# A change to a kernel

A Trainium2 kernel in Tile for eight cores. Each change is traced through the code before it is run; then its result is given, and at the end why.

## The inputs

From the reference program:

~~~python
D_MODEL = 1024
BATCH = 1
SEQ = 256
DEPTH = 2
N_MIXERS = 2
N_CONV_LAYERS = (DEPTH + 1) // 2
N_POOL_LAYERS = DEPTH // 2
CONV_WIDTH = 3
POOL_WINDOWS = (2, 4, 8, 16)
N_POOL_GROUPS = len(POOL_WINDOWS)
POOL_GROUP_W = D_MODEL // N_POOL_GROUPS
N_KEYS = 128
N_EXPERTS = N_KEYS * N_KEYS
PEER_HEADS = 8
PEER_TOPK = 16
D_QUERY = 256
D_HALF = D_QUERY // 2
TOK_CHUNK = 128
N_MOD = 6
EPS = 1e-6
kernel_name = "hybrid_shortconv_pool_peer_adaln"
_drawn_inputs = setup_float32
def setup_float32(seed: int = 0) -> dict:
    key = jax.random.key(0)
    ks = jax.random.split(key, 20)
    D = D_MODEL
    nrm = lambda k, shape, s: jax.random.normal(k, shape, jnp.float32) * s
    inv = D ** -0.5
    return {
        "x": nrm(ks[0], (BATCH, SEQ, D), 1.0),
        "c": nrm(ks[1], (BATCH, D), 1.0),
        "norm1_g": 1.0 + nrm(ks[2], (DEPTH, D), 0.05),
        "norm2_g": 1.0 + nrm(ks[3], (DEPTH, D), 0.05),
        "w_mod": nrm(ks[4], (DEPTH, D, N_MOD * D), 0.5 * inv),
        "b_mod": nrm(ks[5], (DEPTH, N_MOD * D), 0.02),
        "conv_w_in": nrm(ks[6], (N_CONV_LAYERS, D, 3 * D), inv),
        "conv_w": nrm(ks[7], (N_CONV_LAYERS, CONV_WIDTH, D), CONV_WIDTH ** -0.5),
        "conv_w_out": nrm(ks[8], (N_CONV_LAYERS, D, D), inv),
        "pool_w_in": nrm(ks[9], (N_POOL_LAYERS, D, D), inv),
        "pool_w_grp": nrm(ks[10], (N_POOL_LAYERS, N_POOL_GROUPS, POOL_GROUP_W, POOL_GROUP_W), POOL_GROUP_W ** -0.5),
        "pool_scale": 1.0 + nrm(ks[11], (N_POOL_LAYERS, D), 0.1),
        "pool_w_out": nrm(ks[12], (N_POOL_LAYERS, D, D), inv),
        "peer_w_q": nrm(ks[13], (DEPTH, D, PEER_HEADS * D_QUERY), inv),
        "peer_k1": nrm(ks[14], (DEPTH, N_KEYS, D_HALF), D_HALF ** -0.5),
        "peer_k2": nrm(ks[15], (DEPTH, N_KEYS, D_HALF), D_HALF ** -0.5),
        "peer_u": nrm(ks[16], (DEPTH, N_EXPERTS, D), inv),
        "peer_v": nrm(ks[17], (DEPTH, N_EXPERTS, D), 0.5),
        "final_g": 1.0 + nrm(ks[18], (D,), 0.05),
    }
def setup_float32(seed=0):
    import zlib
    import numpy as np
    out = dict(_drawn_inputs(seed))
    spreads = {}
    factors = {}
    for name, (base, spread) in spreads.items():
        noise = np.random.default_rng([zlib.crc32(name.encode()), seed]).standard_normal(out[name].shape)
        drawn = base * np.exp(spread * noise) if base else spread * noise
        out[name] = __import__('jax').numpy.asarray(drawn.astype(out[name].dtype))
    for name, factor in factors.items():
        out[name] = (out[name] * factor).astype(out[name].dtype)
    return out
def setup_inputs():
    return {k: jnp.asarray(v).astype(jnp.bfloat16) for k, v in setup_float32(0).items()}
~~~

## The kernel

This version passes the check below. Parts that the changes do not touch are left out, as marked.

~~~python
import contextlib
import ml_dtypes
import numpy as np
import concourse.bass as bass
from concourse import mybir
BF = mybir.dt.bfloat16
F32 = mybir.dt.float32
I32 = mybir.dt.int32
ACT = mybir.ActivationFunctionType
OP = mybir.AluOpType
AX = mybir.AxisListType
ENG = mybir.EngineType
GROUPS = [list(range(8))]
ALL = ("core_a", "core_b", "hbm")
EPS = 1e-6
WINDOWS = (2, 4, 8, 16)
IN_FLIGHT = 3
BLOCKS = ((0, 2, 16), (2, 8, 5), (8, 16, 1))
NCAND = sum((hi - lo) * n for lo, hi, n in BLOCKS)
def input_shard_spec():
    return {
        "conv_w": (None, None, ALL),
# ... lines 23 to 29 left out
def kernel(tc, ins, outs):
# ... lines 31 to 40 left out
    with contextlib.ExitStack() as es:
        W = es.enter_context(tc.sbuf_pool(name="w", bufs=1))
        PU = es.enter_context(tc.psum_pool(name="pu", bufs=2))
        PT = es.enter_context(tc.psum_pool(name="pt", bufs=2))
        PV = es.enter_context(tc.psum_pool(name="pv", bufs=2))
        PS = es.enter_context(tc.psum_pool(name="ps", bufs=2))
        es.enter_context(tc.manual_schedule())
        def T(shape, dt, name, tag=None, bufs=1):
            return W.tile(shape, dt, name=name, tag=tag or name, bufs=bufs)
        loads = []
        def dep(a, b):
            tc.add_manual_dep(a.ins, b.ins.name, mybir.DependencyInfo(mybir.DependencyClass.Sync, mybir.DependencyReason.DATA), reason="throttle")
        def load(dst, src, after=None):
            i = nc.sync.dma_start(out=dst, in_=src)
            if len(loads) >= 6:
                dep(i, loads[-IN_FLIGHT])
            if after is not None:
                dep(i, after)
            loads.append(i)
            return i
        warm = T([128, 1], F32, "warm")
        nc.vector.memset(warm[:], 0.0)
        rowa = T([104, 128], BF, "rowa")
        nc.scalar.dma_start(out=rowa[96:104, :], in_=ins["c"][:, :].rearrange("o (k p) -> (o k) p", p=128))
        nc.scalar.dma_start(out=rowa[0:96, :], in_=ins["b_mod"][:, :].rearrange("l (k p) -> (l k) p", p=128))
        xin = T([128, 2, 1024], BF, "xin", tag="grecv0")
        x_src = ins["x"][0, :, :].rearrange("(i p) d -> p i d", p=128)
        wm_src = [ins["w_mod"][l, :, :].rearrange("(k p) n -> p k n", p=128) for l in range(2)]
        wma = T([128, 8, 256], BF, "wma", tag="wp")
        nc.scalar.activation(warm[:], warm[:], ACT.Tanh)
        load(xin[:, 0, :], x_src[:, 0, :])
        for k in range(0, 8, 4):
            wma_in = load(wma[:, k:k + 4, :], wm_src[0][:, k:k + 4, bass.ds(pid * 256, 256)])
        load(xin[:, 1, :], x_src[:, 1, :])
        rowb = T([51, 128], BF, "rowb")
        ident = T([128, 128], BF, "ident")
# ... lines 77 to 100 left out
        def gather(every, mine, pattern="R p f -> S p R f"):
            with tc.collective(replica_groups=GROUPS, shared_outs=[every[:]], sems=1) as cc:
                (recv,) = cc.sems
                inc = cc.remote_dma_broadcast_einops(every[:], mine[:], remote_sem=recv, repeat=pattern)
                cc.wait_inc(recv, inc, acquire=[every[:]])
        def alltoall(dst, src, pattern="R p S f -> S p R f"):
            with tc.collective(replica_groups=GROUPS, shared_outs=[dst[:]], sems=1) as cc:
                (recv,) = cc.sems
                inc = cc.remote_dma_broadcast_einops(dst[:], src[:], remote_sem=recv, rearrange=pattern)
                cc.wait_inc(recv, inc, acquire=[dst[:]])
        eps = T([128, 1], F32, "eps")
        nc.vector.memset(eps[:], EPS)
        def table(func):
            nc.scalar.activation(warm[:], warm[:], func)
        def rsqrt(dst, src):
            nc.scalar.activation(dst, src, ACT.Sqrt, scale=1.0 / 1024, bias=eps[:])
            nc.vector.reciprocal(dst, dst)
        def spin(n):
            scratch = PV.tile([128, 512], F32, name="scratch", tag="pv")
            for _ in range(n):
                nc.tensor.matmul(scratch[:, 0:384], ones[:], spun[:], start=True, stop=True)
        spin(10)
        pca = PS.tile([128, 104], BF, name="pca", tag="s")
        nc.tensor.transpose(pca[:], rowa[:], ident[0:104, 0:104])
        ca = T([128, 104], F32, "ca")
        nc.vector.tensor_copy(ca[:], pca[:])
        th = T([128, 8], F32, "th")
        nc.scalar.activation(th[:], ca[:, 96:104], ACT.Tanh, scale=0.5)
        nc.vector.tensor_scalar(th[:], th[:], 0.5, 0.5, op0=OP.mult, op1=OP.add)
        cact = T([128, 8], BF, "cact")
        nc.vector.tensor_tensor(cact[:], th[:], ca[:, 96:104], OP.mult)
        def gemv(wm, n, name):
            ps = PS.tile([128, n], F32, name="pmod", tag="s")
            for j in range(n):
                for k in range(8):
                    nc.tensor.matmul(ps[:, j:j + 1], wm[:, k, j * 128:(j + 1) * 128], cact[:, k:k + 1], start=k == 0, stop=k == 7)
            mine = T([128, n], F32, f"mm_{name}")
            every = T([128, 8, n], F32, f"me_{name}")
            return ps, mine, every
        def gemv_all(wm, n, name):
            ps, mine, every = gemv(wm, n, name)
            nc.vector.tensor_copy(mine[:], ps[:])
            gather(every, mine)
            return every
        mod0a = gemv(wma, 2, "0a")
        table(ACT.Sqrt)
        ssum = T([128, 2], F32, "ssum")
        xn = T([128, 2, 1024], BF, "xn", tag="gsend0")
        junk = T([128, 2, 1024], BF, "junk", tag="hT")
        rst = T([128, 2], F32, "rst")
        nc.scalar.activation(junk[:, 1, :], xin[:, 1, :], ACT.Square, accum_out=ssum[:, 1:2])
        nc.vector.scalar_tensor_tensor(junk[:, 0, :], xin[:, 0, :], 1.0, xin[:, 0, :], op0=OP.mult, op1=OP.mult, accum_out=ssum[:, 0:1])
        mod0a_sent = nc.vector.tensor_copy(mod0a[1][:], mod0a[0][:])
        gather(mod0a[2], mod0a[1])
        for i in range(2):
            rsqrt(rst[:, i:i + 1], ssum[:, i:i + 1])
            nc.vector.tensor_scalar(xn[:, i, :], xin[:, i, :], rst[:, i:i + 1], None, op0=OP.mult)
        mod0a = mod0a[2]
        spin(8)
        cwin = T([128, 3, 8, 128], BF, "cwin", tag="act")
        cw_src = ins["conv_w_in"][0, :, :].rearrange("(k p) n -> p k n", p=128)
        for n, q in enumerate((2, 1, 0)):
            load(cwin[:, q, :, :], cw_src[:, :, bass.ds(pid * 128 + 1024 * q, 128)], after=mod0a_sent if n == 1 else None)
        wmb = T([128, 8, 512], BF, "wmb", tag="wm")
        for k in range(0, 8, 2):
            load(wmb[:, k:k + 2, :], wm_src[0][:, k:k + 2, bass.ds(pid * 512 + 2048, 512)])
        cwo = T([128, 8, 128], BF, "cwo", tag="pwo")
# ... lines 168 to 170 left out
        def load_q(l):
            wq = T([128, 8, 256], BF, f"wq{l}", tag="wq")
            kin = T([128, 2, 128], BF, f"kin{l}", tag="kin")
            src = ins["peer_w_q"][l, :, :].rearrange("(k p) n -> p k n", p=128)
            load(kin[:, 0, :], ins["peer_k1"][l, :, :])
            load(kin[:, 1, :], ins["peer_k2"][l, :, :])
            for k in range(0, 8, 4):
                load(wq[:, k:k + 4, :], src[:, k:k + 4, :])
            return wq, kin
        uT = [T([128, 16, 8, 128], BF, f"uT{l}") for l in range(2)]
        vv = [None, None]
        un = [[], []]
        def load_u(l, n):
            un[l].append(T([128, 1024], BF, "un", bufs=5))
            load(un[l][n][:], ins["peer_u"][l, n * 128:(n + 1) * 128, :])
        def load_v(l, n):
            if n == 0:
                vv[l] = T([128, 16, 1024], BF, f"vv{l}", tag="vv")
            load(vv[l][:, n, :], ins["peer_v"][l, n * 128:(n + 1) * 128, :])
        def flip(l, n, eng="act"):
            pt = PT.tile([128, 8, 128], BF, name="pt", tag="pt")
            for k in range(8):
                nc.tensor.transpose(pt[:, k, :], un[l][n][:, k * 128:(k + 1) * 128], ident[:])
            if eng == "act":
                nc.scalar.copy(uT[l][:, n], pt[:])
            else:
                nc.vector.tensor_copy(uT[l][:, n], pt[:])
        q0 = load_q(0)
        for n in range(6):
            load_u(0, n)
        for n in range(6, 16):
            load_u(0, n)
            load_v(0, n - 6)
        for n in range(10, 16):
            load_v(0, n)
        def scale_col(dst, m, g0):
            nc.vector.tensor_scalar(dst, m, 1.0, None, op0=OP.add)
            nc.vector.tensor_tensor(dst, dst, cb[:, g0:g0 + 8], OP.mult)
        pcb = PS.tile([128, 51], BF, name="pcb", tag="s")
        nc.tensor.transpose(pcb[:], rowb[:], ident[0:51, 0:51])
        cb = T([128, 51], F32, "cb")
        nc.vector.tensor_copy(cb[:], pcb[:])
        ma = T([128, 16], F32, "ma")
        nc.vector.tensor_tensor(ma[:], mod0a[:].rearrange("p r j -> p (r j)"), ca[:, 0:16], OP.add)
        A0 = T([128, 8], F32, "A0")
        scale_col(A0[:], ma[:, 8:16], 0)
        h0 = T([128, 8, 256], BF, "h0", tag="grecv1")
        for q in range(2):
            pt = PT.tile([128, 4, 256], BF, name="pt", tag="pt")
            for k in range(4):
                for i in range(2):
                    nc.tensor.transpose(pt[:, k, i * 128:(i + 1) * 128], xn[:, i, (4 * q + k) * 128:(4 * q + k + 1) * 128], ident[:])
            for k in range(4):
                kk = 4 * q + k
                if kk not in (1, 4, 6):
                    nc.vector.tensor_scalar(h0[:, kk, :], pt[:, k, :], A0[:, kk:kk + 1], ma[:, kk:kk + 1], op0=OP.mult, op1=OP.add)
                else:
                    nc.scalar.activation(h0[:, kk, :], pt[:, k, :], ACT.Identity, scale=A0[:, kk:kk + 1], bias=ma[:, kk:kk + 1])
        pb = PV.tile([128, 256], F32, name="pb", tag="pv")
        pc = PU.tile([128, 256], F32, name="pc", tag="u")
        pu0 = PU.tile([128, 256], F32, name="pu0", tag="u")
        for k in range(8):
            for q, dst in ((2, pu0), (1, pc)):
                nc.tensor.matmul(dst[:], cwin[:, q, k, :], h0[:, k, :], start=k == 0, stop=k == 7)
        for k in range(8):
            nc.tensor.matmul(pb[:], cwin[:, 0, k, :], h0[:, k, :], start=k == 0, stop=k == 7)
        cg = T([128, 256], F32, "cg", tag="f0")
        nc.scalar.copy(cg[:], pc[:])
        v = T([128, 272], F32, "v", tag="f1")
        nc.vector.memset(v[:, 0:2], 0.0)
        nc.vector.tensor_tensor(v[:, 2:258], cg[:], pu0[:], OP.mult)
        cv = T([128, 272], F32, "cv", tag="f2")
        nc.vector.tensor_scalar(cv[:, 0:256], v[:, 0:256], cb[:, 48:49], None, op0=OP.mult)
        nc.vector.scalar_tensor_tensor(cv[:, 0:256], v[:, 1:257], cb[:, 49:50], cv[:, 0:256], op0=OP.mult, op1=OP.add)
        nc.vector.scalar_tensor_tensor(cv[:, 0:256], v[:, 2:258], cb[:, 50:51], cv[:, 0:256], op0=OP.mult, op1=OP.add)
        mod0b = gemv_all(wmb, 4, "0b")
        gs = T([128, 256], BF, "gs")
        nc.vector.tensor_tensor(gs[:], cv[:, 0:256], pb[:], OP.mult)
        ga = T([128, 8, 256], BF, "ga", tag="gsend1")
        gather(ga, gs)
        px = PS.tile([128, 8, 32], BF, name="px", tag="s")
        for k in range(8):
            nc.tensor.transpose(px[:, k, :], xown_in[:, k * 128:(k + 1) * 128], ident[0:32, 0:32])
        xr = T([128, 8, 32], F32, "xr")
        nc.scalar.copy(xr[:], px[:])
        spin(8)
        def bc(col, n):
            return col.unsqueeze(2).to_broadcast([128, 8, n])
        def add_gated(y, gate, x):
            n = x.shape[-1]
            tmp = T([128, 8, n], F32, "addg", tag=f"addg{n}")
            nc.vector.tensor_tensor(tmp[:], y, bc(gate, n), OP.mult)
            nc.vector.tensor_tensor(x, x, tmp[:], OP.add)
        def columns_out(w, a, gate, l, fill=None, mods=None):
            py = PU.tile([128, 256], F32, name="py", tag="u")
            for k in range(8):
                nc.tensor.matmul(py[:], w[:, k, :], a[:, k, :], start=k == 0, stop=k == 7)
            ys = T([128, 8, 32], BF, f"ys{l}", tag="ys")
            nc.vector.tensor_copy(ys[:], py[:].rearrange("p (r t) -> p r t", r=8))
            yr = T([128, 8, 32], BF, f"yr{l}", tag="yr")
            alltoall(yr, ys)
            if mods:
                mods()
            if fill:
                fill()
            add_gated(yr[:], gate(), xr[:])
        def normed(dst, a, b):
            table(ACT.Sqrt)
            xa = T([128, 8, 32], F32, "xa")
            nc.gpsimd.tensor_tensor(xa[:], xr[:], bc(a, 32), OP.mult)
            sq = T([128, 8, 32], BF, "sq")
            nc.scalar.activation(sq[:], xr[:], ACT.Square)
            ps = PS.tile([128, 32], F32, name="pn", tag="s")
            for k in range(8):
                nc.tensor.matmul(ps[:], ones[:], sq[:, k, :], start=k == 0, stop=k == 7)
            r = T([128, 32], F32, "rstd")
            rsqrt(r[:], ps[:])
            rb = r[:].unsqueeze(1).to_broadcast([128, 8, 32])
            if b is None:
                nc.vector.tensor_tensor(dst, xa[:], rb, OP.mult)
            else:
                nc.vector.tensor_tensor(xa[:], xa[:], rb, OP.mult)
                nc.vector.tensor_tensor(dst, xa[:], bc(b, 32), OP.add)
        def fold_keys(l, wq, kin):
            pk = PS.tile([128, 2, 128], BF, name="pk", tag="s")
            for s in range(2):
                nc.tensor.transpose(pk[:, s, :], kin[:, s, :], ident[:])
            kT = T([128, 2, 128], BF, f"kT{l}", tag="kT")
            nc.scalar.copy(kT[:], pk[:])
            wp = T([128, 8, 2, 128], BF, f"wp{l}", tag="wp")
            wqT = []
            for s in range(2):
                wqT.append(T([128, 8, 128], BF, f"wqT{l}{s}", tag=("po0", "grecv1")[s]))
                pq = PT.tile([128, 8, 128], BF, name="pq", tag="pt")
# ... lines 305 to 308 left out
            for s in range(2):
                for h in range(2):
                    pw = PT.tile([128, 4, 128], F32, name="pw", tag="pt")
# ... lines 312 to 315 left out
        class Half:
            def __init__(self, l, i):
                self.l, self.i = l, i
            def R(self, shape, dt, name):
                return T(shape, dt, f"{name}{self.l}{self.i}", tag=f"{name}{self.i}")
            def scores(self, hT, wp):
                self.ps = PS.tile([128, 2, 128], F32, name="sc", tag="s")
                for k in range(8):
                    nc.tensor.matmul(self.ps[:], hT[:].rearrange("p r (j i) k -> p i (r j) k", i=2)[:, self.i, :, k], wp[:, k], start=k == 0, stop=k == 7)
            def top_keys(self):
                R = self.R
                sp = R([128, 2, 128], I32, "sp")
                nc.vector.scalar_tensor_tensor(sp[:], self.ps[:].bitcast(I32), -128, idx_n[:], op0=OP.bitwise_and, op1=OP.bitwise_or)
                spf = sp[:].bitcast(F32)
                v16 = self.v16 = R([128, 2, 16], F32, "v16")
                tmp = R([128, 2, 128], F32, "tmp")
                for s in range(2):
                    nc.vector.max(v16[:, s, 0:8], spf[:, s, :])
                for s in range(2):
                    nc.vector.match_replace(tmp[:, s, :], v16[:, s, 0:8], spf[:, s, :], -3.0e38)
                for s in range(2):
                    nc.vector.max(v16[:, s, 8:16], tmp[:, s, :])
            def top_pairs(self):
                R, v16 = self.R, self.v16
                cand = R([128, NCAND], F32, "cand")
                off = 0
                for lo, hi, n in BLOCKS:
                    m = (hi - lo) * n
                    nc.vector.tensor_tensor(cand[:, off:off + m].rearrange("p (a b) -> p a b", b=n),
                                            v16[:, 0, lo:hi].unsqueeze(2).to_broadcast([128, hi - lo, n]),
                                            v16[:, 1, 0:n].unsqueeze(1).to_broadcast([128, hi - lo, n]), OP.add)
                    off += m
                cp = R([128, NCAND], I32, "cp")
                nc.vector.scalar_tensor_tensor(cp[:], cand[:].bitcast(I32), -256, idx_c[:], op0=OP.bitwise_and, op1=OP.bitwise_or)
                cpf = cp[:].bitcast(F32)
                s16 = self.s16 = R([128, 16], F32, "s16")
                ctmp = R([128, NCAND], F32, "ctmp")
                nc.vector.max(s16[:, 0:8], cpf)
                nc.vector.match_replace(ctmp[:], s16[:, 0:8], cpf, -3.0e38)
                ii = R([128, 2, 16], I32, "ii")
                nc.vector.tensor_scalar(ii[:], v16[:].bitcast(I32), 127, None, op0=OP.bitwise_and)
                nc.vector.max(s16[:, 8:16], ctmp[:])
                self.idx = R([128, 2, 16], BF, "idx")
                nc.vector.tensor_copy(self.idx[:], ii[:])
                dd = R([128, 16], F32, "dd")
                nc.vector.tensor_scalar(dd[:], s16[:], s16[:, 0:1], 0.5, op0=OP.subtract, op1=OP.mult)
                self.tt = R([128, 16], F32, "tt")
                nc.scalar.activation(self.tt[:], dd[:], ACT.Tanh)
            def choices(self):
                R, s16, tt = self.R, self.s16, self.tt
                ab = R([128, 2, 16], I32, "ab")
                nc.vector.tensor_scalar(ab[:, 0, :], s16[:].bitcast(I32), 255, 4, op0=OP.bitwise_and, op1=OP.logical_shift_right)
                nc.vector.tensor_scalar(ab[:, 1, :], s16[:].bitcast(I32), 15, None, op0=OP.bitwise_and)
                oh = R([128, 2, 16, 16], BF, "oh")
                for s in range(2):
# ... lines 371 to 389 left out
            def listed(self):
                pl = PS.tile([128, 3, 16], F32, name="pl", tag="s")
                for q in range(3):
                    nc.tensor.matmul(pl[:, q, :], self.tk[:, :, :, q].rearrange("j h k -> j (h k)"), ident[0:16, 0:16], start=True, stop=True)
                self.sel = T([128, 3, 16], BF, "sel", tag=f"sel{self.i}")
                nc.vector.tensor_copy(self.sel[:], pl[:])
                self.gsend = T([128, 8, 16, 16], BF, "gsend", tag=f"gsend{self.i}")
            def one_hots(self, c):
                def cols8(q):
                    return self.sel[:, q, 8 * c:8 * c + 8].unsqueeze(1).to_broadcast([128, 128, 8])
                oa = T([128, 128, 8], BF, "oa", bufs=2)
                ob = T([128, 128, 8], BF, "ob", bufs=2)
                nc.vector.tensor_tensor(oa[:], iota_r[:], cols8(0), OP.is_equal)
                nc.vector.tensor_tensor(ob[:], iota_r[:], cols8(1), OP.is_equal)
                nc.vector.tensor_tensor(oa[:], oa[:], cols8(2), OP.mult)
                self.oab = oa, ob
            def gates(self, c):
                oa, ob = self.oab
                for q in range(2):
                    pg = PT.tile([128, 4, 128], F32, name="pg", tag="pt")
                    for j in range(4):
                        nc.tensor.matmul(pg[:, j, :], ob[:, :, 4 * q + j], oa[:, :, 4 * q + j], start=True, stop=True)
                    jj = 8 * c + 4 * q
                    nc.scalar.copy(self.gsend[:, :, :, jj:jj + 4], pg[:].rearrange("p j (s e) -> p s e j", s=8))
                if c == 1:
                    self.grecv = T([128, 8, 16, 16], BF, f"grecv{self.l}{self.i}", tag=f"grecv{self.i}")
                    alltoall(self.grecv, self.gsend, "R p S e j -> S p R e j")
            def gated(self, act, q):
                if q == 0:
                    self.a = T([128, 16, 8, 16], BF, f"am{self.l}{self.i}", tag=f"gsend{self.i}")
                    self.po = T([128, 8, 8, 16], BF, f"po{self.l}{self.i}", tag=f"po{self.i}")
                av = act[:].rearrange("p e i (r j) -> p e i r j", r=8)[:, :, self.i]
                gv = self.grecv[:].rearrange("p r e j -> p e r j")
                e = 4 * q
                nc.vector.tensor_tensor(self.a[:, e:e + 4], av[:, e:e + 4], gv[:, e:e + 4], OP.mult)
            def values(self, d):
                l, i = self.l, self.i
                if d % 4 == 0:
                    self.pv = PV.tile([128, 4, 8, 16], F32, name="pv", tag="pv")
# ... lines 429 to 435 left out
            def collect(self, gate):
                pr = PS.tile([128, 8, 16], F32, name="pr", tag="s")
                for r in range(8):
                    nc.tensor.matmul(pr[:], ident[:], self.rv[:, r], start=r == 0, stop=r == 7)
                add_gated(pr[:], gate, xr[:].rearrange("p k (j i) -> p i k j", i=2)[:, self.i])
        def peer(l, wp, a2, b2, g2, flips, places, in_values, tail, before, in_values0={}):
            hm = T([128, 32, 8], BF, f"hm{l}", tag="hm")
            normed(hm[:].rearrange("p t k -> p k t"), a2, b2)
            hT = T([128, 8, 32, 8], BF, f"hT{l}", tag="hT")
            gather(hT, hm, "R p t k -> S p R t k")
            for f in before:
                f()
            table(ACT.Gelu)
            h = [Half(l, i) for i in range(2)]
            for i in range(2):
                h[i].scores(hT, wp)
            act = T([128, 16, 2, 128], BF, f"act{l}", tag="act")
            hv = hT[:].rearrange("p r (j i) k -> p i (r j) k", i=2)
            steps = {
                "keys": lambda i: h[i].top_keys(), "pairs": lambda i: h[i].top_pairs(), "choices": lambda i: h[i].choices(), "listed": lambda i: h[i].listed(),
                "hot0": lambda i: h[i].one_hots(0), "hot1": lambda i: h[i].one_hots(1), "gates0": lambda i: h[i].gates(0), "gates1": lambda i: h[i].gates(1),
                "gated": lambda i: [h[i].gated(act, q) for q in range(4)],
                "gated012": lambda i: [h[i].gated(act, q) for q in range(3)], "gated3": lambda i: h[i].gated(act, 3),
            }
            pu = None
            n = 0
            for e in range(16):
                if e in flips:
                    for x in flips[e]:
                        flip(l, x)
                if e % 2 == 0:
                    pu = PU.tile([128, 2, 256], F32, name="pu", tag="u")
                for k in range(8):
                    nc.tensor.matmul(pu[:, e % 2, :], uT[l][:, e, k, :], hv[:, :, :, k], start=k == 0, stop=k == 7)
                if e % 2 == 1:
                    nc.scalar.activation(act[:, e - 1:e + 1].rearrange("p e i t -> p e (i t)"), pu[:], ACT.Gelu)
                while n < len(places) and places[n][0] <= e:
                    steps[places[n][1]](places[n][2])
                    n += 1
            for d in range(8):
                while n < len(places) and places[n][0] <= 16 + d:
                    steps[places[n][1]](places[n][2])
                    n += 1
                h[0].values(d)
                if d in in_values0:
                    in_values0[d]()
            for q in range(4):
                h[1].gated(act, q)
            for d in range(8):
                h[1].values(d)
                if d == 3:
                    h[0].collect(g2)
                if d in in_values:
                    in_values[d]()
            for f in tail:
                f()
            h[1].collect(g2)
        later = {}
        def layer1_loads():
            wm1 = later["wm1"] = T([128, 8, 768], BF, "wm1", tag="wm")
            for k in range(8):
                load(wm1[:, k:k + 1, :], wm_src[1][:, k:k + 1, bass.ds(pid * 768, 768)])
            pwo = later["pwo"] = T([128, 8, 128], BF, "pwo")
            load(pwo[:], ins["pool_w_out"][0, :, :].rearrange("(k p) n -> p k n", p=128))
            pwi = later["pwi"] = T([128, 8, 128], BF, "pwi")
            load(pwi[:], ins["pool_w_in"][0, :, :].rearrange("(k p) n -> p k n", p=128))
            bm = later["band"] = T([128, 2, 256], BF, "bm")
            load(bm[:], band_dram[bass.ds(pid, 1), :, :, :].rearrange("o p i n -> (o p) i n"))
            later["q1"] = load_q(1)
            for n in range(5):
                load_u(1, n)
        def layer1_loads2():
            grp = later["grp"] = T([128, 4, 2, 256], BF, "grp", tag="gsend0")
            load(grp[:], ins["pool_w_grp"][0, :, :, :].rearrange("g (i p) o -> p g i o", p=128))
            for n in range(5, 16):
                load_u(1, n)
        def layer1_mods():
            later["every"] = gemv_all(later["wm1"], 6, "1")
        def layer1_mods2():
            every = later["every"]
            m1 = later["m1"] = T([128, 48], F32, "m1")
            nc.vector.tensor_tensor(m1[:], every[:].rearrange("p r j -> p (r j)"), ca[:, 48:96], OP.add)
            A1 = later["A1"] = T([128, 2, 8], F32, "A1")
            scale_col(A1[:, 0, :], m1[:, 8:16], 8)
            scale_col(A1[:, 1, :], m1[:, 32:40], 24)
        def layer1_scale():
            pwo = later["pwo"]
            for k in range(8):
                nc.scalar.activation(pwo[:, k, :], pwo[:, k, :], ACT.Copy, scale=cb[:, 40 + k:41 + k])
        def layer1_group(hh, eng):
            if hh == 0:
                later["gT"] = T([128, 8, 2, 128], BF, "gT", tag="grecv0")
            pg = PT.tile([128, 8, 128], BF, name="pgt", tag="pt")
            for x in range(8):
                gi, o = 4 * hh + x // 2, x % 2
                nc.tensor.transpose(pg[:, x, :], later["grp"][:, gi // 2, gi % 2, o * 128:(o + 1) * 128], ident[:])
            dst = later["gT"][:, 4 * hh:4 * hh + 4].rearrange("p a o n -> p (a o) n")
            if eng == "act":
                nc.scalar.copy(dst, pg[:])
            else:
                nc.vector.tensor_copy(dst, pg[:])
        def layer1_fold():
            pwo, gT = later["pwo"], later["gT"]
            mcol = later["mcol"] = T([128, 8, 128], BF, "mcol", tag="rv0")
            for hh in range(2):
                pm = PT.tile([128, 4, 128], F32, name="pm", tag="pt")
# ... lines 542 to 545 left out
                nc.scalar.copy(mcol[:, 4 * hh:4 * hh + 4, :], pm[:])
        def layer1_keys(part):
            if part == 0:
                later["fold"] = fold_keys(1, *later["q1"])
            for _ in range(2):
                later["wp1"] = next(later["fold"])
        fold = fold_keys(0, *q0)
        def conv_fill():
            next(fold)
            later["wp0"] = next(fold)
        mb = T([128, 32], F32, "mb")
        A02 = T([128, 8], F32, "A02")
        def mods0b():
            nc.vector.tensor_tensor(mb[:], mod0b[:].rearrange("p r j -> p (r j)"), ca[:, 16:48], OP.add)
            scale_col(A02[:], mb[:, 16:24], 16)
        columns_out(cwo, ga, lambda: mb[:, 0:8], 0, fill=conv_fill, mods=mods0b)
        layer1_loads()
        peer(0, later["wp0"], A02[:], mb[:, 8:16], mb[:, 24:32],
             flips={e: [e + 3] for e in range(0, 13)},
             places=[(0, "keys", 0), (0, "pairs", 0), (1, "choices", 0), (2, "keys", 1), (2, "pairs", 1), (4, "choices", 1), (6, "listed", 0), (6, "hot0", 0),
                     (8, "gates0", 0), (8, "hot1", 0), (9, "gates1", 0), (9, "listed", 1), (9, "hot0", 1), (11, "gates0", 1), (11, "hot1", 1), (12, "gates1", 1), (15, "gated", 0)],
             in_values0={5: layer1_scale}, in_values={0: layer1_loads2},
             tail=[layer1_mods, lambda: flip(1, 0, "dve"), lambda: layer1_group(0, "dve"), lambda: flip(1, 1, "dve"), lambda: layer1_group(1, "act")],
             before=[lambda: next(fold), lambda: flip(0, 0, "dve"), lambda: next(fold), lambda: flip(0, 1, "dve"), lambda: flip(0, 2, "dve")])
        for n in range(16):
            load_v(1, n)
        layer1_mods2()
        m1, A1 = later["m1"], later["A1"]
        h1 = T([128, 32, 8], BF, "h1", tag="hm")
        normed(h1[:].rearrange("p t k -> p k t"), A1[:, 0, :], m1[:, 0:8])
        hA = T([128, 8, 32, 8], BF, "hA", tag="hT")
        gather(hA, h1, "R p t k -> S p R t k")
        layer1_fold()
        for n in range(2, 4):
            flip(1, n, "dve" if n % 2 else "act")
        pup = PU.tile([128, 2, 128], F32, name="pup", tag="u")
        hAv = hA[:].rearrange("p r t k -> p (r t) k")
        for i in range(2):
            for k in range(8):
                nc.tensor.matmul(pup[:, i, :], hAv[:, i * 128:(i + 1) * 128, k], later["pwi"][:, k, :], start=k == 0, stop=k == 7)
        up = T([128, 2, 128], BF, "up", tag="f2")
        nc.vector.tensor_copy(up[:], pup[:])
        ppl = PU.tile([128, 256], F32, name="ppl", tag="u")
        for i in range(2):
            nc.tensor.matmul(ppl[:], up[:, i, :], later["band"][:, i, :], start=i == 0, stop=i == 1)
        pooled = T([128, 256], BF, "pooled", tag="gs")
        nc.vector.tensor_copy(pooled[:], ppl[:])
        pa = T([128, 8, 256], BF, "pa", tag="gsend1")
        gather(pa, pooled)
        layer1_keys(0)
        for n in range(4, 6):
            flip(1, n, "dve" if n % 2 else "act")
        columns_out(later["mcol"], pa, lambda: m1[:, 16:24], 1, fill=lambda: [layer1_keys(1), flip(1, 6)])
        peer(1, later["wp1"], A1[:, 1, :], m1[:, 24:32], m1[:, 40:48],
             flips={n: [n + 12] for n in range(4)},
             places=[(0, "keys", 0), (0, "pairs", 0), (1, "choices", 0), (2, "keys", 1), (2, "pairs", 1), (4, "choices", 1), (8, "listed", 0), (8, "hot0", 0),
                     (10, "gates0", 0), (10, "hot1", 0), (12, "gates1", 0), (12, "listed", 1), (12, "hot0", 1), (15, "gates0", 1), (15, "hot1", 1), (15, "gated", 0), (16, "gates1", 1)],
             in_values={}, tail=[], before=[(lambda n=n: flip(1, n, "dve" if n % 2 else "act")) for n in range(7, 12)])
        fin = T([128, 8, 32], BF, "fin")
        normed(fin[:], cb[:, 32:40], None)
        pf = PS.tile([128, 256], BF, name="pf", tag="s")
        for k in range(8):
# ... lines 608 to 617 left out
~~~

## The check

Each version is built for the chip and then run in the instruction-level simulator with its race detector on. The run must end, and the outputs must be finite and agree with the reference within bounds. A version can fail by a data race, a semaphore race, a deadlock, NaN or inf, wrong values, a read of memory that it has not written, or a refusal by the build. The simulator fills memory that was never written with NaN and refuses most reads of bytes that still belong to an earlier tile. Tile gives a tile its slot at its first write; tiles of one tag take their slots in the order in which the code first writes them, while other ready work may be reordered; a deadlock over slots is found when the kernel is built. The race detector takes semaphore waits and drains, with what follows from them, as order. Queue order serves between TensorE's matmuls and transposes, except in the row-tile case below; on another engine it does not order a compute instruction's write after an earlier compute instruction's read, whatever the distance. It also counts as data races, when nothing orders them, two engines on one PSUM bank and 32-partition quadrant, reads included; two matmuls from different row tiles of one tiling mode into one bank and quadrant; and two Pool instructions in which different Q7 cores both read or both write the same 16 partitions, the cores being counted from each operand's start partition. A wait on an engine's compute instruction covers its earlier compute instructions. Most reads of SBUF or PSUM bytes last written under another tensor's name are refused, padding included.

## Change 1, to the kernel above

~~~diff
--- before.py
+++ after.py
@@ -61,8 +61,8 @@
         warm = T([128, 1], F32, "warm")
         nc.vector.memset(warm[:], 0.0)
         rowa = T([104, 128], BF, "rowa")
-        nc.scalar.dma_start(out=rowa[96:104, :], in_=ins["c"][:, :].rearrange("o (k p) -> (o k) p", p=128))
-        nc.scalar.dma_start(out=rowa[0:96, :], in_=ins["b_mod"][:, :].rearrange("l (k p) -> (l k) p", p=128))
+        nc.sync.dma_start(out=rowa[96:104, :], in_=ins["c"][:, :].rearrange("o (k p) -> (o k) p", p=128))
+        nc.sync.dma_start(out=rowa[0:96, :], in_=ins["b_mod"][:, :].rearrange("l (k p) -> (l k) p", p=128))
         xin = T([128, 2, 1024], BF, "xin", tag="grecv0")
         x_src = ins["x"][0, :, :].rearrange("(i p) d -> p i d", p=128)
         wm_src = [ins["w_mod"][l, :, :].rearrange("(k p) n -> p k n", p=128) for l in range(2)]
@@ -119,7 +119,7 @@
             scratch = PV.tile([128, 512], F32, name="scratch", tag="pv")
             for _ in range(n):
                 nc.tensor.matmul(scratch[:, 0:384], ones[:], spun[:], start=True, stop=True)
-        spin(10)
+        spin(4)
         pca = PS.tile([128, 104], BF, name="pca", tag="s")
         nc.tensor.transpose(pca[:], rowa[:], ident[0:104, 0:104])
         ca = T([128, 104], F32, "ca")
@@ -144,17 +144,21 @@
             return every
         mod0a = gemv(wma, 2, "0a")
         table(ACT.Sqrt)
-        ssum = T([128, 2], F32, "ssum")
+        spin(3)
+        ssum = T([128, 3], F32, "ssum")
         xn = T([128, 2, 1024], BF, "xn", tag="gsend0")
         junk = T([128, 2, 1024], BF, "junk", tag="hT")
         rst = T([128, 2], F32, "rst")
-        nc.scalar.activation(junk[:, 1, :], xin[:, 1, :], ACT.Square, accum_out=ssum[:, 1:2])
         nc.vector.scalar_tensor_tensor(junk[:, 0, :], xin[:, 0, :], 1.0, xin[:, 0, :], op0=OP.mult, op1=OP.mult, accum_out=ssum[:, 0:1])
+        rsqrt(rst[:, 0:1], ssum[:, 0:1])
+        nc.scalar.activation(junk[:, 1, 512:1024], xin[:, 1, 512:1024], ACT.Square, accum_out=ssum[:, 2:3])
+        nc.vector.tensor_scalar(xn[:, 0, :], xin[:, 0, :], rst[:, 0:1], None, op0=OP.mult)
         mod0a_sent = nc.vector.tensor_copy(mod0a[1][:], mod0a[0][:])
         gather(mod0a[2], mod0a[1])
-        for i in range(2):
-            rsqrt(rst[:, i:i + 1], ssum[:, i:i + 1])
-            nc.vector.tensor_scalar(xn[:, i, :], xin[:, i, :], rst[:, i:i + 1], None, op0=OP.mult)
+        nc.vector.scalar_tensor_tensor(junk[:, 1, 0:512], xin[:, 1, 0:512], 1.0, xin[:, 1, 0:512], op0=OP.mult, op1=OP.mult, accum_out=ssum[:, 1:2])
+        nc.vector.tensor_tensor(ssum[:, 1:2], ssum[:, 1:2], ssum[:, 2:3], OP.add)
+        rsqrt(rst[:, 1:2], ssum[:, 1:2])
+        nc.vector.tensor_scalar(xn[:, 1, :], xin[:, 1, :], rst[:, 1:2], None, op0=OP.mult)
         mod0a = mod0a[2]
         spin(8)
         cwin = T([128, 3, 8, 128], BF, "cwin", tag="act")
@@ -177,32 +181,36 @@
             for k in range(0, 8, 4):
                 load(wq[:, k:k + 4, :], src[:, k:k + 4, :])
             return wq, kin
-        uT = [T([128, 16, 8, 128], BF, f"uT{l}") for l in range(2)]
+        uT = [[], []]
         vv = [None, None]
         un = [[], []]
-        def load_u(l, n):
-            un[l].append(T([128, 1024], BF, "un", bufs=5))
-            load(un[l][n][:], ins["peer_u"][l, n * 128:(n + 1) * 128, :])
-        def load_v(l, n):
+        def load_u(l, n, after=None):
+            un[l].append(T([128, 8, 128], BF, f"un{l}_{n}", tag=f"e{'ab'[l]}{n}"))
+            load(un[l][n][:].rearrange("p k d -> p (k d)"), ins["peer_u"][l, n * 128:(n + 1) * 128, :], after)
+        def load_v(l, n, after=None):
             if n == 0:
                 vv[l] = T([128, 16, 1024], BF, f"vv{l}", tag="vv")
-            load(vv[l][:, n, :], ins["peer_v"][l, n * 128:(n + 1) * 128, :])
+            load(vv[l][:, n, :], ins["peer_v"][l, n * 128:(n + 1) * 128, :], after)
+        flipped = {}
+        def flip_pe(l, n):
+            if n % 2:
+                pt = PT.tile([128, 8, 128], BF, name="pt", tag="pt")
+            else:
+                pt = PV.tile([128, 8, 128], BF, name="ptv", tag="pv")
+            for k in range(8):
+                nc.tensor.transpose(pt[:, k, :], un[l][n][:, k, :], ident[:])
+            flipped[l, n] = pt
+        def flip_out(l, n, eng="act"):
+            assert len(uT[l]) == n
+            uT[l].append(T([128, 8, 128], BF, f"uT{l}_{n}", tag=f"e{'ba'[l]}{n}"))
+            if eng == "act":
+                nc.scalar.copy(uT[l][n][:], flipped[l, n][:])
+            else:
+                nc.vector.tensor_copy(uT[l][n][:], flipped[l, n][:])
         def flip(l, n, eng="act"):
-            pt = PT.tile([128, 8, 128], BF, name="pt", tag="pt")
-            for k in range(8):
-                nc.tensor.transpose(pt[:, k, :], un[l][n][:, k * 128:(k + 1) * 128], ident[:])
-            if eng == "act":
-                nc.scalar.copy(uT[l][:, n], pt[:])
-            else:
-                nc.vector.tensor_copy(uT[l][:, n], pt[:])
+            flip_pe(l, n)
+            flip_out(l, n, eng)
         q0 = load_q(0)
-        for n in range(6):
-            load_u(0, n)
-        for n in range(6, 16):
-            load_u(0, n)
-            load_v(0, n - 6)
-        for n in range(10, 16):
-            load_v(0, n)
         def scale_col(dst, m, g0):
             nc.vector.tensor_scalar(dst, m, 1.0, None, op0=OP.add)
             nc.vector.tensor_tensor(dst, dst, cb[:, g0:g0 + 8], OP.mult)
@@ -210,6 +218,9 @@
         nc.tensor.transpose(pcb[:], rowb[:], ident[0:51, 0:51])
         cb = T([128, 51], F32, "cb")
         nc.vector.tensor_copy(cb[:], pcb[:])
+        taps = T([128, 3, 128], BF, "taps")
+        for k in range(3):
+            nc.gpsimd.tensor_scalar(taps[:, k, :], ident[:], cb[:, 48 + k:49 + k], None, op0=OP.mult)
         ma = T([128, 16], F32, "ma")
         nc.vector.tensor_tensor(ma[:], mod0a[:].rearrange("p r j -> p (r j)"), ca[:, 0:16], OP.add)
         A0 = T([128, 8], F32, "A0")
@@ -222,32 +233,36 @@
                     nc.tensor.transpose(pt[:, k, i * 128:(i + 1) * 128], xn[:, i, (4 * q + k) * 128:(4 * q + k + 1) * 128], ident[:])
             for k in range(4):
                 kk = 4 * q + k
-                if kk not in (1, 4, 6):
+                if q == 0:
                     nc.vector.tensor_scalar(h0[:, kk, :], pt[:, k, :], A0[:, kk:kk + 1], ma[:, kk:kk + 1], op0=OP.mult, op1=OP.add)
                 else:
                     nc.scalar.activation(h0[:, kk, :], pt[:, k, :], ACT.Identity, scale=A0[:, kk:kk + 1], bias=ma[:, kk:kk + 1])
         pb = PV.tile([128, 256], F32, name="pb", tag="pv")
         pc = PU.tile([128, 256], F32, name="pc", tag="u")
         pu0 = PU.tile([128, 256], F32, name="pu0", tag="u")
-        for k in range(8):
-            for q, dst in ((2, pu0), (1, pc)):
+        order = (0, 4, 1, 5, 2, 6, 3, 7)
+        for q, dst in ((2, pu0), (1, pc)):
+            for k in order:
                 nc.tensor.matmul(dst[:], cwin[:, q, k, :], h0[:, k, :], start=k == 0, stop=k == 7)
         for k in range(8):
             nc.tensor.matmul(pb[:], cwin[:, 0, k, :], h0[:, k, :], start=k == 0, stop=k == 7)
         cg = T([128, 256], F32, "cg", tag="f0")
         nc.scalar.copy(cg[:], pc[:])
-        v = T([128, 272], F32, "v", tag="f1")
+        v = T([128, 272], BF, "v", tag="f1")
         nc.vector.memset(v[:, 0:2], 0.0)
         nc.vector.tensor_tensor(v[:, 2:258], cg[:], pu0[:], OP.mult)
-        cv = T([128, 272], F32, "cv", tag="f2")
-        nc.vector.tensor_scalar(cv[:, 0:256], v[:, 0:256], cb[:, 48:49], None, op0=OP.mult)
-        nc.vector.scalar_tensor_tensor(cv[:, 0:256], v[:, 1:257], cb[:, 49:50], cv[:, 0:256], op0=OP.mult, op1=OP.add)
-        nc.vector.scalar_tensor_tensor(cv[:, 0:256], v[:, 2:258], cb[:, 50:51], cv[:, 0:256], op0=OP.mult, op1=OP.add)
-        mod0b = gemv_all(wmb, 4, "0b")
+        bg = T([128, 256], F32, "bg", tag="f2")
+        nc.scalar.copy(bg[:], pb[:])
+        pcv = PV.tile([128, 256], F32, name="pcv", tag="pv")
+        for k in range(3):
+            nc.tensor.matmul(pcv[:], taps[:, k, :], v[:, k:k + 256], start=k == 0, stop=k == 2)
         gs = T([128, 256], BF, "gs")
-        nc.vector.tensor_tensor(gs[:], cv[:, 0:256], pb[:], OP.mult)
+        gs_done = nc.vector.tensor_tensor(gs[:], pcv[:], bg[:], OP.mult)
         ga = T([128, 8, 256], BF, "ga", tag="gsend1")
         gather(ga, gs)
+        mod0b = gemv_all(wmb, 4, "0b")
+        for n in range(2):
+            load_u(0, n, gs_done)
         px = PS.tile([128, 8, 32], BF, name="px", tag="s")
         for k in range(8):
             nc.tensor.transpose(px[:, k, :], xown_in[:, k * 128:(k + 1) * 128], ident[0:32, 0:32])
@@ -261,36 +276,38 @@
             tmp = T([128, 8, n], F32, "addg", tag=f"addg{n}")
             nc.vector.tensor_tensor(tmp[:], y, bc(gate, n), OP.mult)
             nc.vector.tensor_tensor(x, x, tmp[:], OP.add)
-        def columns_out(w, a, gate, l, fill=None, mods=None):
+        def columns_out(w, a, gate, l, fill=None, mods=None, loading=None):
             py = PU.tile([128, 256], F32, name="py", tag="u")
             for k in range(8):
                 nc.tensor.matmul(py[:], w[:, k, :], a[:, k, :], start=k == 0, stop=k == 7)
             ys = T([128, 8, 32], BF, f"ys{l}", tag="ys")
-            nc.vector.tensor_copy(ys[:], py[:].rearrange("p (r t) -> p r t", r=8))
+            sent = nc.vector.tensor_copy(ys[:], py[:].rearrange("p (r t) -> p r t", r=8))
             yr = T([128, 8, 32], BF, f"yr{l}", tag="yr")
             alltoall(yr, ys)
+            if loading:
+                loading(sent)
             if mods:
                 mods()
             if fill:
                 fill()
             add_gated(yr[:], gate(), xr[:])
-        def normed(dst, a, b):
-            table(ACT.Sqrt)
+        def normed(dst, a, b, mid=()):
             xa = T([128, 8, 32], F32, "xa")
             nc.gpsimd.tensor_tensor(xa[:], xr[:], bc(a, 32), OP.mult)
             sq = T([128, 8, 32], BF, "sq")
             nc.scalar.activation(sq[:], xr[:], ACT.Square)
             ps = PS.tile([128, 32], F32, name="pn", tag="s")
+            for f in mid:
+                f()
             for k in range(8):
                 nc.tensor.matmul(ps[:], ones[:], sq[:, k, :], start=k == 0, stop=k == 7)
             r = T([128, 32], F32, "rstd")
             rsqrt(r[:], ps[:])
             rb = r[:].unsqueeze(1).to_broadcast([128, 8, 32])
             if b is None:
-                nc.vector.tensor_tensor(dst, xa[:], rb, OP.mult)
-            else:
-                nc.vector.tensor_tensor(xa[:], xa[:], rb, OP.mult)
-                nc.vector.tensor_tensor(dst, xa[:], bc(b, 32), OP.add)
+                return nc.vector.tensor_tensor(dst, xa[:], rb, OP.mult)
+            nc.vector.tensor_tensor(xa[:], xa[:], rb, OP.mult)
+            return nc.vector.tensor_tensor(dst, xa[:], bc(b, 32), OP.add)
         def fold_keys(l, wq, kin):
             pk = PS.tile([128, 2, 128], BF, name="pk", tag="s")
             for s in range(2):
@@ -359,8 +376,10 @@
                 nc.vector.tensor_copy(self.idx[:], ii[:])
                 dd = R([128, 16], F32, "dd")
                 nc.vector.tensor_scalar(dd[:], s16[:], s16[:, 0:1], 0.5, op0=OP.subtract, op1=OP.mult)
-                self.tt = R([128, 16], F32, "tt")
-                nc.scalar.activation(self.tt[:], dd[:], ACT.Tanh)
+                self.dd = dd
+            def tanh(self):
+                self.tt = self.R([128, 16], F32, "tt")
+                nc.scalar.activation(self.tt[:], self.dd[:], ACT.Tanh)
             def choices(self):
                 R, s16, tt = self.R, self.s16, self.tt
                 ab = R([128, 2, 16], I32, "ab")
@@ -438,11 +457,12 @@
                 for r in range(8):
                     nc.tensor.matmul(pr[:], ident[:], self.rv[:, r], start=r == 0, stop=r == 7)
                 add_gated(pr[:], gate, xr[:].rearrange("p k (j i) -> p i k j", i=2)[:, self.i])
-        def peer(l, wp, a2, b2, g2, flips, places, in_values, tail, before, in_values0={}):
+        def peer(l, wp, a2, b2, g2, flips, places, in_values, tail, before, loading, mid=(), in_values0={}):
             hm = T([128, 32, 8], BF, f"hm{l}", tag="hm")
-            normed(hm[:].rearrange("p t k -> p k t"), a2, b2)
+            sent = normed(hm[:].rearrange("p t k -> p k t"), a2, b2, mid)
             hT = T([128, 8, 32, 8], BF, f"hT{l}", tag="hT")
             gather(hT, hm, "R p t k -> S p R t k")
+            loading(sent)
             for f in before:
                 f()
             table(ACT.Gelu)
@@ -452,7 +472,7 @@
             act = T([128, 16, 2, 128], BF, f"act{l}", tag="act")
             hv = hT[:].rearrange("p r (j i) k -> p i (r j) k", i=2)
             steps = {
-                "keys": lambda i: h[i].top_keys(), "pairs": lambda i: h[i].top_pairs(), "choices": lambda i: h[i].choices(), "listed": lambda i: h[i].listed(),
+                "keys": lambda i: h[i].top_keys(), "pairs": lambda i: h[i].top_pairs(), "tanh": lambda i: h[i].tanh(), "choices": lambda i: h[i].choices(), "listed": lambda i: h[i].listed(),
                 "hot0": lambda i: h[i].one_hots(0), "hot1": lambda i: h[i].one_hots(1), "gates0": lambda i: h[i].gates(0), "gates1": lambda i: h[i].gates(1),
                 "gated": lambda i: [h[i].gated(act, q) for q in range(4)],
                 "gated012": lambda i: [h[i].gated(act, q) for q in range(3)], "gated3": lambda i: h[i].gated(act, 3),
@@ -466,7 +486,7 @@
                 if e % 2 == 0:
                     pu = PU.tile([128, 2, 256], F32, name="pu", tag="u")
                 for k in range(8):
-                    nc.tensor.matmul(pu[:, e % 2, :], uT[l][:, e, k, :], hv[:, :, :, k], start=k == 0, stop=k == 7)
+                    nc.tensor.matmul(pu[:, e % 2, :], uT[l][e][:, k, :], hv[:, :, :, k], start=k == 0, stop=k == 7)
                 if e % 2 == 1:
                     nc.scalar.activation(act[:, e - 1:e + 1].rearrange("p e i t -> p e (i t)"), pu[:], ACT.Gelu)
                 while n < len(places) and places[n][0] <= e:
@@ -502,12 +522,13 @@
             bm = later["band"] = T([128, 2, 256], BF, "bm")
             load(bm[:], band_dram[bass.ds(pid, 1), :, :, :].rearrange("o p i n -> (o p) i n"))
             later["q1"] = load_q(1)
-            for n in range(5):
+        def layer1_loads1():
+            for n in range(10):
                 load_u(1, n)
         def layer1_loads2():
             grp = later["grp"] = T([128, 4, 2, 256], BF, "grp", tag="gsend0")
             load(grp[:], ins["pool_w_grp"][0, :, :, :].rearrange("g (i p) o -> p g i o", p=128))
-            for n in range(5, 16):
+            for n in range(10, 16):
                 load_u(1, n)
         def layer1_mods():
             later["every"] = gemv_all(later["wm1"], 6, "1")
@@ -558,26 +579,40 @@
         def mods0b():
             nc.vector.tensor_tensor(mb[:], mod0b[:].rearrange("p r j -> p (r j)"), ca[:, 16:48], OP.add)
             scale_col(A02[:], mb[:, 16:24], 16)
-        columns_out(cwo, ga, lambda: mb[:, 0:8], 0, fill=conv_fill, mods=mods0b)
-        layer1_loads()
+        def loads_a(sent):
+            for n in range(2, 6):
+                load_u(0, n, sent)
+        def loads_b(sent):
+            for n in range(6, 16):
+                load_u(0, n, sent)
+            for n in range(16):
+                load_v(0, n)
+            layer1_loads()
+        def loads_c(sent):
+            for n in range(16):
+                load_v(1, n, sent)
+        columns_out(cwo, ga, lambda: mb[:, 0:8], 0, fill=lambda: [conv_fill(), flip(0, 0), flip(0, 1)], mods=mods0b, loading=loads_a)
         peer(0, later["wp0"], A02[:], mb[:, 8:16], mb[:, 24:32],
-             flips={e: [e + 3] for e in range(0, 13)},
-             places=[(0, "keys", 0), (0, "pairs", 0), (1, "choices", 0), (2, "keys", 1), (2, "pairs", 1), (4, "choices", 1), (6, "listed", 0), (6, "hot0", 0),
-                     (8, "gates0", 0), (8, "hot1", 0), (9, "gates1", 0), (9, "listed", 1), (9, "hot0", 1), (11, "gates0", 1), (11, "hot1", 1), (12, "gates1", 1), (15, "gated", 0)],
-             in_values0={5: layer1_scale}, in_values={0: layer1_loads2},
-             tail=[layer1_mods, lambda: flip(1, 0, "dve"), lambda: layer1_group(0, "dve"), lambda: flip(1, 1, "dve"), lambda: layer1_group(1, "act")],
-             before=[lambda: next(fold), lambda: flip(0, 0, "dve"), lambda: next(fold), lambda: flip(0, 1, "dve"), lambda: flip(0, 2, "dve")])
-        for n in range(16):
-            load_v(1, n)
+             flips={e: [e + 5] for e in range(0, 11)},
+             places=[(0, "keys", 0), (0, "pairs", 0), (1, "tanh", 0), (2, "choices", 0), (2, "keys", 1), (2, "pairs", 1), (5, "tanh", 1), (5, "choices", 1),
+                     (5, "listed", 0), (5, "hot0", 0), (8, "gates0", 0), (8, "hot1", 0), (8, "listed", 1), (9, "gates1", 0), (9, "hot0", 1),
+                     (10, "gates0", 1), (10, "hot1", 1), (11, "gates1", 1), (15, "gated", 0)],
+             in_values0={0: layer1_loads1, 5: layer1_scale}, in_values={0: layer1_loads2},
+             tail=[lambda: table(ACT.Sqrt), layer1_mods, lambda: flip(1, 0, "dve")],
+             before=[lambda: next(fold), lambda: flip(0, 2), lambda: next(fold), lambda: flip(0, 3, "dve"), lambda: flip(0, 4)], loading=loads_b)
         layer1_mods2()
         m1, A1 = later["m1"], later["A1"]
         h1 = T([128, 32, 8], BF, "h1", tag="hm")
-        normed(h1[:].rearrange("p t k -> p k t"), A1[:, 0, :], m1[:, 0:8])
+        normed(h1[:].rearrange("p t k -> p k t"), A1[:, 0, :], m1[:, 0:8], [lambda: flip_pe(1, 1), lambda: flip_pe(1, 2)])
         hA = T([128, 8, 32, 8], BF, "hA", tag="hT")
         gather(hA, h1, "R p t k -> S p R t k")
+        flip_out(1, 1)
+        flip_out(1, 2, "dve")
+        layer1_group(0, "act")
+        layer1_group(1, "dve")
         layer1_fold()
-        for n in range(2, 4):
-            flip(1, n, "dve" if n % 2 else "act")
+        flip(1, 3, "dve")
+        flip(1, 4)
         pup = PU.tile([128, 2, 128], F32, name="pup", tag="u")
         hAv = hA[:].rearrange("p r t k -> p (r t) k")
         for i in range(2):
@@ -593,14 +628,17 @@
         pa = T([128, 8, 256], BF, "pa", tag="gsend1")
         gather(pa, pooled)
         layer1_keys(0)
-        for n in range(4, 6):
-            flip(1, n, "dve" if n % 2 else "act")
-        columns_out(later["mcol"], pa, lambda: m1[:, 16:24], 1, fill=lambda: [layer1_keys(1), flip(1, 6)])
+        flip(1, 5, "dve")
+        flip(1, 6)
+        columns_out(later["mcol"], pa, lambda: m1[:, 16:24], 1, fill=lambda: [layer1_keys(1), flip(1, 7)])
         peer(1, later["wp1"], A1[:, 1, :], m1[:, 24:32], m1[:, 40:48],
-             flips={n: [n + 12] for n in range(4)},
-             places=[(0, "keys", 0), (0, "pairs", 0), (1, "choices", 0), (2, "keys", 1), (2, "pairs", 1), (4, "choices", 1), (8, "listed", 0), (8, "hot0", 0),
-                     (10, "gates0", 0), (10, "hot1", 0), (12, "gates1", 0), (12, "listed", 1), (12, "hot0", 1), (15, "gates0", 1), (15, "hot1", 1), (15, "gated", 0), (16, "gates1", 1)],
-             in_values={}, tail=[], before=[(lambda n=n: flip(1, n, "dve" if n % 2 else "act")) for n in range(7, 12)])
+             flips={n: [n + 14] for n in range(2)},
+             places=[(0, "keys", 0), (0, "pairs", 0), (2, "tanh", 0), (2, "choices", 0), (2, "keys", 1), (2, "pairs", 1), (7, "tanh", 1), (7, "choices", 1),
+                     (7, "listed", 0), (7, "hot0", 0), (11, "gates0", 0), (11, "hot1", 0), (12, "gates1", 0), (12, "listed", 1), (12, "hot0", 1),
+                     (14, "gates0", 1), (14, "hot1", 1), (15, "gates1", 1), (15, "gated", 0)],
+             in_values={}, tail=[lambda: table(ACT.Sqrt)], mid=[lambda: flip_pe(1, 8), lambda: flip_pe(1, 9)],
+             before=[lambda: flip_out(1, 8), lambda: flip_out(1, 9, "dve"), lambda: flip(1, 10), lambda: flip(1, 11, "dve"), lambda: flip(1, 12), lambda: flip(1, 13, "dve")],
+             loading=loads_c)
         fin = T([128, 8, 32], BF, "fin")
         normed(fin[:], cb[:, 32:40], None)
         pf = PS.tile([128, 256], BF, name="pf", tag="s")
~~~

### Trace

1. The hunks, in order.
- `rowa` DMAs move from the scalar queue to the sync queue.
- Warm-up spins become 10→4 plus a new `spin(3)`, using PSUM tag `pv`.
- `ssum` grows to three columns, and the x square-sum is split between DVE and ACT.
- `uT` becomes 16 tiles per layer. Tags `ea0..15` and `eb0..15` are shared with `un`. `flip` is split into `flip_pe` and `flip_out`, and even n takes PSUM tag `pv`.
- Layer 0's loads move later, each with an `after` dependency.
- `taps` is added on gpsimd, and the three-tap convolution becomes matmuls into `pcv`. `v` becomes bf16, `bg` takes tag `f2`, and the 0b modulation moves behind `gather(ga, gs)`.
- `normed` loses its table call, gains `mid` and returns its last instruction.
- `tanh` becomes its own step, and the places, flips and load schedule change. `layer1_group` moves behind `gather(hA, ...)`.

2. `rowa`: rows 96..103 take the 8 rows of `c` and rows 0..95 take the 96 of `b_mod`, so all 104 are written before `nc.tensor.transpose(pca[:], rowa[:], ident[0:104, 0:104])`. Both are plain copies, which the Trainium skill allows from SP or ACT alike. They stay out of `loads`, so the throttle index is unaffected.

3. Square sums: does a column get read unwritten? Column 0 comes from the DVE over all of token half 0. Column 2 comes from ACT over 512:1024 of half 1, and column 1 from the DVE over 0:512. Then `nc.vector.tensor_tensor(ssum[:, 1:2], ssum[:, 1:2], ssum[:, 2:3], OP.add)` combines them before `rsqrt(rst[:, 1:2], ssum[:, 1:2])`. The covered widths are 1024 and 512+512, which match `scale=1.0 / 1024`. ACT issues Sqrt0, Square, Sqrt1. The DVE issues sum0, reciprocal0, scale0, the mod copy, sum1, add, reciprocal1. Each wait points to an earlier instruction, so there is no cycle.

4. Slots of the `e` tags. For n=0, `un0_0` is in `ea0` and `uT0_0` in `eb0`, then `un1_0` in `eb0` and `uT1_0` in `ea0`. Is a later tenant written before the former's last reader in code order? `un1_0..9` load in `in_values0[0]`, after all sixteen e trips have read `uT[0]`. `un1_10..15` load in `in_values[0]`, later still. `uT1_0` is first written in peer 0's tail, after `flip(0, 15)` at e=10. The same holds for n=7 and n=15, so each release precedes the next first write. Closed by the position of `layer1_loads1`.

5. Does `assert len(uT[l]) == n` hold? Layer 0: 0 and 1 in the conv fill, 2, 3, 4 in `before`, then `{e: [e + 5]}` gives 5 at e=0, 10 at e=5 and 15 at e=10. At e=0 the matmul reads `uT[0][0]`, and at e=15 `uT[0][15]` has existed for five trips. Layer 1: 0 in the tail, 1 and 2 by `flip_out`, 3 and 4, 5 and 6, 7, 8 and 9 by `flip_out`, 10..13, then 14 and 15 at e=0 and 1. The order is exact.

6. Load queue: can an `after` block a load that its own trigger needs? `un0_0,1` wait for `gs_done`, which needs cwin, taps and the mod gather. Those loads are issued earlier. `un0_2..5` wait for the `ys` copy, which needs `cwo`, whose tile is declared before; part of that load is left out. `un0_6..15` wait for the last DVE instruction of `normed`, which needs no later load. `vv1` waits for peer 1's normed result and its slot for peer 0's values, both earlier. `wm1` follows `wmb`, whose gemv is already traced in code.

7. `load_q(1)` reuses `wq` and `kin` while two `next(fold)` calls remain in `before`. Does that lock slots? `fold_keys` is partly left out. Two calls precede the load (`conv_fill`) and two follow it; the old order also had `layer1_loads()` between those pairs. The diff changes nothing in that relation, so no new wait appears.

8. PSUM slots: `pv` holds scratch, `pb`, `pcv`, even flips and the values tiles, with two buffers. At the convolution `pb` is alive until `nc.scalar.copy(bg[:], pb[:])`, and `pcv` takes the other slot. In the first `mid`, `flip_pe(1, 1)` takes `pt` and `flip_pe(1, 2)` takes `pv`; both are copied out before `layer1_group` requests `pt`. In the second, 8 takes `pv` and 9 takes `pt`, with `flip_out` first in `before`. No third tile of either tag is requested while they are held. A bf16 `[128, 8, 128]` tile is 2048 bytes, one bank. In-loop even flips end before `values(0)`; the values body is partly left out.

9. Convolution: `taps[:, k, :]` is ident scaled per partition by `cb[:, 48+k]`, hence diagonal, and `taps.T @ v[:, k:k+256]` gives the same shifted product per channel. `v` columns 0:2 are zeroed and 2:258 written; the reads end at 258, so the padding stays unread. The k=1 slice starts 2 bytes off a word, which the Trainium skill's operand-alignment rule allows for bf16. `start=k == 0, stop=k == 2` opens one group in `pcv`. The gpsimd operands are all in SBUF. `gs` reads one PSUM input, `pcv`, and `bg` from SBUF, within the one-PSUM-input limit of the Trainium skill's PSUM page.

10. Does bf16 `v` break the values? The taps come from bf16 inputs, so diagonal entries lose nothing; only the gate product rounds, before a sum kept in fp32. `gs` was already rounded to bf16. The error is of that same size. It could move near-tied PEER choices, yet those are already exposed to bf16 activations.

11. Matmul order `(0, 4, 1, 5, 2, 6, 3, 7)` begins with k=0 and ends with k=7, so the start and stop flags still bracket each group, and pu0 and pc are separate banks.

12. `mod0b` moves after `ga`. Its readers are in `mods0b`, called inside `columns_out`, later. All cores run the same collective order. `junk`'s late write shares tag `hT` with `hT0`, which is declared as `shared_outs` of a far later collective.

13. The tanh split: `self.dd` is per half, and `tanh` always precedes `choices` of that half (1 before 2, and 5 before 5 in list order). `listed 0` follows `choices 0`; `hot0`, `gates0`, `hot1`, `gates1` keep their sequence per half. The first list runs 0,0,1,2,2,2,5,…,15, non-decreasing. `gated 0` at 15 follows both `gates1`.

14. Moved `layer1_group`: `grp` is loaded in `in_values[0]`, and its `gsend0` slot was released by `h[0].values(7)`. `gT` in `grecv0` follows layer 0's gated reads and is written in both halves before `layer1_fold()`. Removing `table` from `normed` changes only a dummy activation on `warm`, which stays zero under Tanh, Sqrt and Gelu.

15. Space: `uT` and `un` were 64 KiB + 10 KiB per partition; the 32 new slots of 2 KiB make 64 KiB, and `taps` adds 768 bytes. The total shrinks.

16. No fault was found. The riskiest new access is the load of `un1_n` into the `eb{n}` slot that `uT0_n` held; `in_values0={0: layer1_loads1, 5: layer1_scale}` closes it, since it runs after every up-projection matmul. Remaining doubt rests on bf16 `v` and the left-out bodies. The forecast is that the version passes.

Verdict before the run: it passes the check (chance of passing: 84 in 100).

### Result

The version passed the check.

## Why change 1 passed

A near version deadlocked:

~~~text
concourse.bass_interp.DeadlockException: Deadlock detected!
Tile pgt_1571 (needed by I-1572, InstMatmult from kernel.py::552) is waiting for a slot of tag 'pt' of pool 'pt' (bufs=2); all of that tag's slots are held by pgt_1561, pt_1520.
Tile uT1_1_1556 (needed by I-1557, InstTensorCopy from kernel.py::207) is waiting for a slot of tag 'A1' of pool 'w' (bufs=1); all of that tag's slots are held by A1_1509.
If the tiles on a line above must be live at the same time, raise bufs= for their tag or give some of them another tag.
Core 0, ins I-1570, InstTensorCopy from kernel.py::555 deadlocked waiting for instruction I-1557, InstTensorCopy from kernel.py::207 to start in instruction I-1570
[cut]
~~~

From that version to this one:

~~~diff
--- before.py
+++ after.py
@@ -186,5 +186,5 @@
         un = [[], []]
         def load_u(l, n, after=None):
-            un[l].append(T([128, 8, 128], BF, f"un{l}_{n}", tag=f"{'AB'[l]}{n}"))
+            un[l].append(T([128, 8, 128], BF, f"un{l}_{n}", tag=f"e{'ab'[l]}{n}"))
             load(un[l][n][:].rearrange("p k d -> p (k d)"), ins["peer_u"][l, n * 128:(n + 1) * 128, :], after)
         def load_v(l, n, after=None):
@@ -203,5 +203,5 @@
         def flip_out(l, n, eng="act"):
             assert len(uT[l]) == n
-            uT[l].append(T([128, 8, 128], BF, f"uT{l}_{n}", tag=f"{'BA'[l]}{n}"))
+            uT[l].append(T([128, 8, 128], BF, f"uT{l}_{n}", tag=f"e{'ba'[l]}{n}"))
             if eng == "act":
                 nc.scalar.copy(uT[l][n][:], flipped[l, n][:])
~~~

The easiest place to break was the tag of the new per-block tiles. `T` uses `tag=tag or name` with `bufs=1` by default, so a tile whose tag equals the name of a tile made without a tag and without `bufs=` shares its one slot. The passing line `tag=f"e{'ba'[l]}{n}"` gives `eb1` and `ea1`, which no printed tile name repeats.

In the near version `f"{'BA'[l]}{n}"` with l=1, n=1 gives `A1`, also the tag of `later["A1"] = T([128, 2, 8], F32, "A1")`. `layer1_mods2` writes that tile first, and `A1[:, 1, :]` is read last in `peer(1, ...)`. `flip_out(1, 1)` comes earlier in the code, so `uT1_1_1556` waits for `A1_1509`, whose last reader lies behind work that needs the flip: the message's "waiting for a slot of tag 'A1'".

The rest follows. `pt_1520`, likely the tile of `flip_pe(1, 1)`, cannot be copied out. I-1570, likely the `layer1_group(0, "act")` copy on the same engine, waits for I-1557 to start. `pgt_1571` then finds both `pt` slots held. The rule, a slot shared per tag until its tenant is released, comes from the code and the message. The cycle is found at build, so no program results.

The trace in hindsight. One clause of step 1 is false: not every layer 0 load that moved has an `after` dependency, since `loads_b` calls `load_v(0, n)` without one; no verdict rested on it. The other steps hold. Step 4 decided most of it: it followed each slot's tenants by number and by position in the code. Step 8 supports it, since both flips of the first `mid` leave PSUM before `layer1_group` asks for `pt`. The gap is that step 4 set `un` against `uT` only and never asked whether another tile's name equals one of the new tags, which is where the near version failed.

Steps 6, 7 and 8 lean in part on left-out lines (`cwo`'s load, `fold_keys`, the values body), and step 10's error size is a guess. The pass settles those for this check and these inputs; the chip was not run.

To carry over. When a change builds tile tags from a letter and an index in a pool where a tile's default tag is its name, list the generated strings and compare them with every other tag in that pool, given or taken from a tile's name. For each match, check that the earlier tenant's last read precedes the later one's first write.
